# A change to a kernel

A Trainium2 kernel in Tile for eight cores. Each change is traced through the code before it is run; then its result is given, and at the end why.

## The inputs

From the reference program:

~~~python
D_MODEL = 1024
BATCH = 1
SEQ = 256
DEPTH = 2
HEAD_DIM = 64
D_MIX = D_MODEL
DN_HEADS = 6
DN_WIDTH = DN_HEADS * HEAD_DIM
FX_HEADS = 6
FX_WIDTH = FX_HEADS * HEAD_DIM
POOL_GROUPS = 4
POOL_WIDTH = D_MIX - DN_WIDTH - FX_WIDTH
POOL_GROUP_DIM = POOL_WIDTH // POOL_GROUPS
POOL_WINDOWS = (2, 4, 8, 16)
CONV_WIDTH = 4
DN_CHUNK = 64
FX_BLOCK = 128
D_FF = 2816
N_EXPERTS = 8
TOP_K = 2
D_FF_EXPERT = 1536
N_DENSE = (DEPTH + 1) // 2
N_MOE = DEPTH // 2
EPS = 1e-6
N_IN = 4 * DN_WIDTH + 2 * DN_HEADS + 3 * FX_WIDTH + FX_HEADS + POOL_WIDTH
kernel_name = 'hybrid_deltanet_fox_pool_moe'
F32 = jnp.float32
_drawn_inputs = setup_float32
def setup_float32(seed: int = 0) -> dict:
    key = jax.random.key(0)
    ks = list(jax.random.split(key, 32))
    counter = [0]
    def nk():
        counter[0] += 1
        return ks[counter[0] - 1]
    def nrm(shape, scale):
        return scale * jax.random.normal(nk(), shape, F32)
    def gain(shape):
        return 1.0 + nrm(shape, 0.05)
    L = DEPTH
    x = nrm((BATCH, SEQ, D_MODEL), 1.0)
    norm1 = gain((L, D_MODEL))
    w_in = nrm((L, D_MODEL, N_IN), D_MODEL ** -0.5)
    dn_conv = nrm((L, CONV_WIDTH, 3 * DN_WIDTH), CONV_WIDTH ** -0.5)
    dn_a_log = jnp.log(jax.random.uniform(nk(), (L, DN_HEADS), F32, 1.0, 16.0))
    dt0 = jnp.exp(jax.random.uniform(nk(), (L, DN_HEADS), F32, math.log(1e-3), math.log(1e-1)))
    dn_dt_bias = dt0 + jnp.log(-jnp.expm1(-dt0))
    dn_onorm = gain((L, HEAD_DIM))
    fx_qnorm = gain((L, HEAD_DIM))
    fx_knorm = gain((L, HEAD_DIM))
    fx_f_bias = 2.0 + nrm((L, FX_HEADS), 0.5)
    pool_w = nrm((L, POOL_GROUPS, POOL_GROUP_DIM, POOL_GROUP_DIM), POOL_GROUP_DIM ** -0.5)
    pool_scale = 1.0 + nrm((L, POOL_WIDTH), 0.1)
    w_out = nrm((L, D_MIX, D_MODEL), 0.5 * D_MIX ** -0.5)
    norm2 = gain((L, D_MODEL))
    ffn_gate = nrm((N_DENSE, D_MODEL, D_FF), D_MODEL ** -0.5)
    ffn_up = nrm((N_DENSE, D_MODEL, D_FF), D_MODEL ** -0.5)
    ffn_down = nrm((N_DENSE, D_FF, D_MODEL), 0.5 * D_FF ** -0.5)
    router = nrm((N_MOE, D_MODEL, N_EXPERTS), D_MODEL ** -0.5)
    moe_gate = nrm((N_MOE, N_EXPERTS, D_MODEL, D_FF_EXPERT), D_MODEL ** -0.5)
    moe_up = nrm((N_MOE, N_EXPERTS, D_MODEL, D_FF_EXPERT), D_MODEL ** -0.5)
    moe_down = nrm((N_MOE, N_EXPERTS, D_FF_EXPERT, D_MODEL), 0.5 * D_FF_EXPERT ** -0.5)
    return {'x': x, 'norm1': norm1, 'w_in': w_in, 'dn_conv': dn_conv, 'dn_a_log': dn_a_log,
            'dn_dt_bias': dn_dt_bias, 'dn_onorm': dn_onorm, 'fx_qnorm': fx_qnorm, 'fx_knorm': fx_knorm,
            'fx_f_bias': fx_f_bias, 'pool_w': pool_w, 'pool_scale': pool_scale, 'w_out': w_out,
            'norm2': norm2, 'ffn_gate': ffn_gate, 'ffn_up': ffn_up, 'ffn_down': ffn_down,
            'router': router, 'moe_gate': moe_gate, 'moe_up': moe_up, 'moe_down': moe_down}
def setup_float32(seed=0):
    import zlib
    import numpy as np
    out = dict(_drawn_inputs(seed))
    spreads = {}
    factors = {'fx_qnorm': 3.781, 'fx_knorm': 3.669}
    for name, (base, spread) in spreads.items():
        noise = np.random.default_rng([zlib.crc32(name.encode()), seed]).standard_normal(out[name].shape)
        drawn = base * np.exp(spread * noise) if base else spread * noise
        out[name] = __import__('jax').numpy.asarray(drawn.astype(out[name].dtype))
    for name, factor in factors.items():
        out[name] = (out[name] * factor).astype(out[name].dtype)
    return out
def setup_inputs():
    return {k: jnp.asarray(v).astype(jnp.bfloat16) for k, v in setup_float32(0).items()}
~~~

## The kernel

This version passes the check below. Parts that the changes do not touch are left out, as marked.

~~~python
import contextlib
import concourse.bass as bass
from concourse import mybir
F32 = mybir.dt.float32
BF = mybir.dt.bfloat16
I32 = mybir.dt.int32
AF = mybir.ActivationFunctionType
OP = mybir.AluOpType
AX = mybir.AxisListType
ET = mybir.EngineType
GROUPS = [list(range(8))]
AX8 = ("core_a", "core_b", "hbm")
EPS = 1e-6
NEG = -1.0e30
CLAMP = 40.0
LNEXP = "natural_log_exp_and_others"
def input_shard_spec():
    return {
        "w_out": (None, None, AX8),
        "ffn_gate": (None, None, AX8),
        "ffn_up": (None, None, AX8),
        "ffn_down": (None, AX8, None),
        "router": (None, AX8, None),
        "moe_gate": (None, AX8, None, None),
        "moe_up": (None, AX8, None, None),
        "moe_down": (None, AX8, None, None),
    }
def kernel(tc, ins, outs):
    nc = tc.nc
    with (
        tc.sbuf_pool(name="const", bufs=1) as cp,
        tc.sbuf_pool(name="work", bufs=1) as wp,
        tc.psum_pool(name="psum", bufs=2) as pp,
        nc.allow_low_precision("bf16 operands with fp32 accumulation"),
    ):
        with tc.manual_schedule(engines={ET.PE, ET.Activation, ET.DVE, ET.Pool}):
            _body(tc, nc, ins, outs[0], cp, wp, pp)
def _body(tc, nc, ins, out, cp, wp, pp):
    V, A, G, PE, SP = nc.vector, nc.scalar, nc.gpsimd, nc.tensor, nc.sync
    mm = PE.matmul
    def ct(shape, dt, name):
        return cp.tile(shape, dt, name=name)
    def wt(shape, dt, name, bufs=1):
        return wp.tile(shape, dt, name=name, tag=name, bufs=bufs)
    def ps(tag, shape, dt=F32):
        return pp.tile(shape, dt, name="ps_" + tag, tag=tag)
    TAGS = ("pj", "c0", "c1", "fx")
    def rng(v, lo, hi):
        return nc.s_assert_within(v, lo, hi, skip_runtime_bounds_check_because="function of the core index in range(8)")
    def off(eng):
        pid = eng.partition_id()
        is6 = rng(eng.snap((pid * 43) >> 8), 0, 1)
        is7 = rng(eng.snap((pid + 1) >> 3), 0, 1)
        h = rng(eng.snap(pid - is6 - is7), 0, 5)
        return pid, is6, is7, h
    def spin(n, rhs=None, tag="pj"):
        w = 512 if rhs is None else 256
        p = ps(tag, [128, 512])
        for i in range(n):
            mm(p[:, 0:w], lhsT=warm[:, 0:128], rhs=warm[:] if rhs is None else rhs,
               start=True, stop=True)
    warm = ct([128, 512], BF, "warm")
# ... lines 63 to 65 left out
    A.dma_start(out=stg0[:], in_=ins["norm1"][0].rearrange("(k p) -> k p", p=128))
    A.preload_act_table_set(LNEXP)
    xtok = cp.tile([128, 2, 1024], BF, name="xtok", tag="ag", bufs=3)
# ... lines 69 to 72 left out
    for l in range(2):
        W3.append(cp.tile([128, 8, 3, 128], BF, name=f"W3_{l}", tag=f"W3_{l}"))
# ... lines 75 to 77 left out
    def load_wab(l, e):
        e.dma_start(out=wab[:, l, :, 0:12], in_=wv[l][:, :, 1536:1548])
        e.dma_start(out=wab[:, l, :, 12:18], in_=wv[l][:, :, 2700:2706])
    load_wab(0, A)
    pb3 = ct([70, 3, 12], BF, "pb3")
    def load_pb3():
      for j, nm in enumerate(("dn_dt_bias", "dn_a_log", "fx_f_bias")):
        SP.dma_start(out=pb3[64:70, j, :], in_=ins[nm].rearrange("l h -> (l h)").unsqueeze(0).to_broadcast([6, 12]))
    pid, is6, is7, h = off(SP)
    def load_w3(l, b):
        if b == 0:
            o1 = h * 64 + is6 * (2706 - 320) + is7 * 128
            o2 = h * 64 + 1548 + is6 * (2770 - 1868) + is7 * 128
        else:
            o1 = h * 64 + 384 * b
            o2 = h * 64 + 1548 + 384 * b
        SP.dma_start(out=W3[l][:, :, b, 0:64], in_=wv[l][:, :, bass.ds(rng(SP.snap(o1), 0, 2898), 64)])
        SP.dma_start(out=W3[l][:, :, b, 64:128], in_=wv[l][:, :, bass.ds(rng(SP.snap(o2), 0, 2898), 64)])
    def load_w4(l):
        SP.dma_start(out=W4[l][:, :, 0:64], in_=wv[l][:, :, bass.ds(h * 64 + 1152, 64)])
# ... lines 98 to 120 left out
    def load_wo(l):
        wo = ins["w_out"][l]
        SP.dma_start(out=Wo[0:64, l, 0:6, :], in_=wo[0:384, :].rearrange("(k p) c -> p k c", p=64))
        SP.dma_start(out=Wo[64:128, l, 0:6, :], in_=wo[384:768, :].rearrange("(k p) c -> p k c", p=64))
        SP.dma_start(out=Wo[:, l, 6:8, :], in_=wo[768:1024, :].rearrange("(k p) c -> p k c", p=128))
# ... lines 126 to 144 left out
    def load_moe(k):
        SP.dma_start(out=Mg[:, k:k + 2, :], in_=mg[:, k:k + 2, :])
        SP.dma_start(out=Mu[:, k:k + 2, :], in_=mu[:, k:k + 2, :])
    load_moe(0)
    def load_moe_mid():
        V.memset(Mg[0:1, 2:6:2, 0:1], 0.0)
        V.memset(Mu[0:1, 2:6:2, 0:1], 0.0)
        load_moe(2)
        load_moe(4)
    def load_moe_rest():
        V.memset(Mg[0:1, 6, 0:1], 0.0)
        V.memset(Mu[0:1, 6, 0:1], 0.0)
        V.memset(Md[0:1, 0:12:4, 0:1], 0.0)
        load_moe(6)
        for k in range(0, 12, 4):
            SP.dma_start(out=Md[:, k:k + 4, :], in_=md[:, k:k + 4, :])
# ... lines 161 to 167 left out
    R = slice(64, 70)
    clampt = ct([128, 1], F32, "clampt")
# ... lines 170 to 172 left out
    G.affine_select(out=e6[R, :], in_=e6[R, :], pattern=[[-1, 6]], compare_op=OP.is_equal,
                    fill=0.0, base=0, channel_multiplier=1)
    keep = ct([70, 256], BF, "keep")
    G.memset(keep[R, :], 1.0)
    TLF = ct([128, 128], F32, "TLF")
    xrow = ct([128, 3, 256], F32, "xrow")
    bcol = ct([128, 1], F32, "bcol")
    G.memset(bcol[:], 0.0)
    for t in (TLF,):
        G.memset(t[:], 0.0)
        G.memset(t[R, :], 1.0)
    onesr = ct([128, 128], F32, "onesr")
    G.memset(onesr[:], 1.0 / (16 * 1024))
    tab = ct([128, 4, 8], F32, "tab")
    G.memset(tab[:], 0.0)
    G.memset(tab[:, 0, 0:6], 1.0)
    G.memset(tab[64:128, 1, :], 1.0)
# ... lines 190 to 203 left out
    ident = ct([128, 128], BF, "ident")
# ... lines 205 to 209 left out
    mF = ct([128, 128], BF, "mF")
# ... lines 211 to 216 left out
    def ecol(i):
        return e6[R, i:i + 1]
    rc_ = ct([70, 16], F32, "rc_")
    def rcol(i):
        return rc_[R, i:i + 1]
# ... lines 222 to 240 left out
    V.tensor_scalar(nhsel[:], hsel, -0.5, None, OP.mult)
    def rsqrt(o, i, scale=1.0, post=-0.5):
        A.activation(o, i, AF.Ln, bias=epst[0:o.shape[0], :], scale=scale)
        A.activation(o, o, AF.Exp, scale=post)
    xT0 = cp.tile([128, 8, 256], BF, name="xT0", tag="ag", bufs=3)
    gT = ct([128, 8], F32, "gT")
    pg0 = ps("pj", [128, 8], BF)
    PE.transpose(pg0[:], stg0[:], ident[0:8, 0:8])
    V.tensor_copy(gT[:], pg0[:])
    junk = cp.tile([128, 8, 128], BF, name="junk", tag="agh", bufs=4)
# ... lines 251 to 266 left out
    def w4_cols(l):
        for j, (c0, s0) in enumerate(((hv, 0), (hv + 6, 1), (hv + 12, 2))):
            V.tensor_copy(W4[l][:, :, 64 + s0:70:3], wab[:, l, :, bass.ds(c0, 1)].to_broadcast([128, 8, 2]))
# ... lines 270 to 274 left out
    pr0 = ps("fx", [128, 256])
# ... lines 276 to 279 left out
    def first_r():
        return r0
# ... lines 282 to 295 left out
    def rscales():
        for l in range(2):
            V.tensor_scalar(rcol(13 + l), ea[R, l:l + 1], ecol(0), None, OP.mult)
            V.tensor_scalar(rcol(11 + l), rcol(13 + l), -1.0, None, OP.mult)
            V.tensor_scalar(rcol(6 + l), ea[R, l:l + 1], ecol(3), -1.0, OP.mult, OP.mult)
            V.tensor_tensor(rcol(6 + l), rcol(6 + l), fb[R, :], OP.add)
# ... lines 302 to 314 left out
    def conv_cols():
        p = ps("c1", [64, 24], BF)
        PE.transpose(p[:], stgA[:], ident[0:24, 0:24])
        V.tensor_copy(sA_[:], p[:])
    def conv_diags(l):
        for b in (1, 0, 2):
            r = b * 8 + l * 4
            G.tensor_tensor(cdiag[:, r:r + 4, :], ident[0:64, 0:64].unsqueeze(1).to_broadcast([64, 4, 64]),
                            sA_[:, r:r + 4].unsqueeze(2).to_broadcast([64, 4, 64]), OP.mult)
    sT = ct([128, 12], F32, "sT")
    pls_ = ct([128, 2], F32, "pls_")
# ... lines 326 to 329 left out
    def pool_consts():
        G.memset(icnt[:], 1.0)
        G.tensor_scalar(icnt[:], icnt[:], ic16[:, 15:16], None, OP.mult)
        G.tensor_copy(icnt[:, 0:16], ic16[:])
    def late_params():
        p = ps("c0", [128, 12], BF)
        PE.transpose(p[:], stag[0:12, :], ident[0:12, 0:12])
        V.tensor_copy(sT[:], p[:])
        V.tensor_scalar(sT[64:128, 0:2], sT[64:128, 0:2], 0.125, None, OP.mult)
        V.memset(sT[0:64, 0:2], 0.125)
        V.memset(sT[0:64, 2:4], 1.0)
        V.tensor_scalar(onq[:], sT[0:64, 4:6], hsel[0:64, :], None, OP.mult)
        V.tensor_scalar(pls_[:], sT[:, 6:8], psel[:], None, OP.mult)
    def residual():
        pr = ps("c0", [128, 256])
        for b in range(2):
            mm(pr[:, b * 128:(b + 1) * 128], lhsT=xtok[:, b, bass.ds(pidp * 128, 128)], rhs=ident[:],
               start=True, stop=True)
        A.copy(res0[:], pr[:])
# ... lines 349 to 352 left out
    def moe_consts():
        G.tensor_scalar(io1[:], io_i[:], 1.0, None, OP.add)
        G.tensor_scalar(tri[:], io_i[:], io_pf[:], None, OP.is_ge)
        G.memset(onesb[:], 1.0)
        G.tensor_copy(Wr[:], Wrb[:])
    def exchange(sends, name):
        with multi([d for d, *_ in sends]) as send:
            for d, src, kind, pat in sends:
                send(d, src, kind, pat)
# ... lines 362 to 365 left out
            def send(d, src, kind, pat):
                sem = sems.pop(0)
                inc = cc.remote_dma_broadcast_einops(d[:], src, remote_sem=sem, **{kind: pat})
                pend.append((sem, inc, d))
            def wait():
                for sem, inc, d in pend:
                    cc.wait_inc(sem, inc, acquire=[d[:]])
                pend.clear()
# ... lines 374 to 376 left out
    def agtile(name):
        return cp.tile([128, 8, 256], BF, name=name, tag="ag", bufs=3)
    def allgather(src, name):
        dst = agtile(name)
        exchange([(dst, src, "repeat", "R p f -> S p R f")], name)
        return dst
    def share_x(res, gcol, name):
        xs = wt([128, 256], BF, "xs")
        V.tensor_scalar(xs[:], res[:], gcol, None, OP.mult)
        sq = wt([128, 256], BF, "sqs")
        A.activation(sq[:], res[:], AF.Square)
        p = ps("fx", [16, 256])
        mm(p[:], lhsT=ones16[:], rhs=sq[:], start=True, stop=True)
        ssr = wt([16, 256], F32, "ssr")
        V.tensor_copy(ssr[:], p[:])
        spin(3)
        spin(8, xs[:])
        dst = agtile(name)
        ssa = wt([128, 256], F32, "ssa")
        exchange([(dst, xs[:], "repeat", "R p f -> S p R f"),
                  (ssa, ssr[:], "repeat", "R p f -> S (R p) f")], name)
        return dst, ssa
    def row_rms(ssa):
        p = ps("fx", [128, 256])
        mm(p[:], lhsT=onesr[:], rhs=ssa[:], start=True, stop=True)
        r = wt([128, 256], F32, "r")
        rsqrt(r[:], p[:])
        return r
    D = slice(0, 64)
    H = slice(64, 128)
    JB = ((0, 256, 0), (256, 128, 128))
    def mixer(l, xT, rfun):
        pad = wt([128, 3, 260], BF, "pad")
        G.memset(pad[:, :, 0:4], 0.0)
        if l:
            r = rfun()
        p4 = ps("pj", [70, 256])
        for k in range(8):
            mm(p4[:], lhsT=W4[l][:, k, :], rhs=xT[:, k, :], start=(k == 0), stop=(k == 7))
        if l == 0:
            conv_cols()
            conv_diags(0)
            r = rfun()
        t4 = wt([70, 256], F32, "t4")
        V.tensor_tensor(t4[:], p4[:], r[0:70, :], OP.mult)
        rx = wt([70, 256], F32, "rx")
        ra = wt([70, 256], F32, "ra")
        A.activation(ra[R, :], t4[R, :], AF.Abs, scale=rcol(2), bias=rcol(4 + l))
        A.activation(ra[R, :], ra[R, :], AF.Exp, scale=-1.0)
        A.activation(ra[R, :], ra[R, :], AF.Ln, bias=1.0)
        sz = wt([64, 256], F32, "sz")
        G.tensor_scalar(sz[:], t4[D, :], -CLAMP, None, OP.max)
        qk = wt([128, 2, 256], BF, "qk")
        vT = wt([128, 256], BF, "vT")
        val = wt([70, 256], F32, "val")
        XR, XL, XLb = (xrow[:, i, :] for i in range(3))
        pj = {}
        def proj(b, tag):
            pj[b] = ps(tag, [128, 256])
            for k in range(8):
                mm(pj[b][:], lhsT=W3[l][:, k, b, :], rhs=xT[:, k, :], start=(k == 0), stop=(k == 7))
        def scaled(b):
            V.tensor_tensor(pad[:, b, 4:260], pj[b][:], r[:], OP.mult)
        pc = {}
        sk = wt([64, 256], F32, "sk")
        cl = wt([64, 2, 256], F32, "cl")
        sg = wt([64, 2, 256], F32, "sg")
        def conv(b, tag):
            pc[b] = ps(tag, [64, 256])
            for tau in range(4):
                mm(pc[b][:], lhsT=cdiag[:, b * 8 + l * 4 + tau, :], rhs=pad[D, b, 1 + tau:257 + tau],
                   start=(tau == 0), stop=(tau == 3))
        def sig(t, i, src=None):
            A.activation(t, t if src is None else src, AF.Ln if i == 1 else AF.Exp, **(
                dict(bias=1.0) if i == 1 else dict(scale=-1.0)))
        def clamped(t, b):
            V.tensor_scalar(t, pc[b][:], -CLAMP, None, OP.max)
        proj(1, "pj")
        scaled(1)
        G.tensor_copy(qk[H, 1, :], pad[H, 1, 4:260])
        V.tensor_scalar(rx[R, :], t4[R, :], rcol(2), rcol(4 + l), OP.mult, OP.add)
        proj(0, "c0")
        conv(1, "fx")
        scaled(0)
        G.tensor_copy(qk[H, 0, :], pad[H, 0, 4:260])
# ... lines 462 to 466 left out
        for i in range(3):
            sig(sk[:], i)
        V.scalar_tensor_tensor(rx[R, :], rx[R, :], 0.0, ra[R, :], OP.max, OP.add)
        V.tensor_tensor_scan(val[R, :], keep[R, :], rx[R, :], 0.0, OP.mult, OP.add)
        proj(2, "c1")
        conv(0, "fx")
        A.activation(XR[R, :], val[R, :], AF.Identity, scale=rcol(6 + l), bias=rcol(8))
        V.tensor_scalar(XLb[R, :], val[R, :], rcol(11 + l), rcol(15), OP.mult, OP.add)
        sqk = wt([128, 2, 256], BF, "sqk")
        V.tensor_tensor(qk[D, 1, :], sk[:], pc[1][:], OP.mult)
        V.tensor_tensor(sqk[:, 1, :], qk[:, 1, :], qk[:, 1, :], OP.mult)
        scaled(2)
        V.tensor_scalar(XL[R, :], val[R, :], rcol(11 + l), rcol(9), OP.mult, OP.add)
        clamped(cl[:, 0, :], 0)
        if l == 0:
            pool_consts()
            late_params()
        Z = 16
        xp = wt([128, Z + 256], F32, "xp")
        G.memset(xp[:, 0:Z], 0.0)
        G.tensor_copy(xp[:, Z:], pad[:, 0, 4:260])
        sA = wt([128, Z + 256], F32, "sA")
        tA = wt([128, Z + 256], F32, "tA")
        G.memset(sA[:, 0:1], 0.0)
        G.tensor_tensor(sA[:, 1:], xp[:, 1:], xp[:, 0:Z + 255], OP.add)
        for w, c in ((2, 1), (4, 2), (8, 3)):
            G.tensor_scalar(tA[:, w:], sA[:, 0:Z + 256 - w], sel[:, c:c + 1], None, OP.mult)
            G.tensor_tensor(sA[:, w:], sA[:, w:], tA[:, w:], OP.add)
        G.tensor_tensor(sA[:, Z:], sA[:, Z:], icnt[:], OP.mult)
        yp = wt([128, 256], BF, "yp")
        G.tensor_tensor(yp[:], sA[:, Z:], xp[:, Z:], OP.subtract)
        def expo_mat(x_, lhs, js=(0, 1)):
            for j in js:
                c0, n, i0 = JB[j]
                mm(x_[:, c0:c0 + n], lhsT=lhs[:, 128 * j:128 * j + 128], rhs=XR[:, i0:i0 + n], start=True, stop=False)
                mm(x_[:, c0:c0 + 128], lhsT=ident[:], rhs=mP[:], start=False, stop=True)
        EA = wt([128, 512], BF, "EA")
        EP = wt([128, 384], BF, "EP")
        rn = wt([128, 2, 256], F32, "rn")
        qn = wt([128, 2, 256], BF, "qn")
        spin(2, tag="c0")
        XA = ps("c0", [128, 512])
        expo_mat(XA, XLb, (0,))
        pn1 = ps("pj", [128, 256])
        mm(pn1[:], lhsT=bd[:], rhs=sqk[:, 1, :], start=True, stop=True)
        expo_mat(XA, XLb, (1,))
        conv(2, "fx")
        clamped(cl[:, 1, :], 2)
        XP = ps("fx", [128, 512])
        expo_mat(XP, XL)
        rsqrt(rn[:, 1, :], pn1[:])
        A.activation(EA[:, 0:384], XA[:, 0:384], AF.Exp)
        V.scalar_tensor_tensor(qn[:, 1, :], qk[:, 1, :], sT[:, 2 + l:3 + l], rn[:, 1, :], OP.mult, OP.mult)
        KK = ps("pj", [128, 512])
        for j, (c0, n, i0) in enumerate(JB):
            mm(KK[:, c0:c0 + n], lhsT=qn[D, 1, 128 * j:128 * j + 128], rhs=qn[D, 1, i0:i0 + n], start=True, stop=True)
        for i in range(3):
            sig(sg[:], i, cl[:] if i == 0 else None)
        def diag(t):
            return t.rearrange("p (a b) -> p a b", a=2)[:, :, 0:128]
        def lm(i):
            return lmask[:, i, :].unsqueeze(1).to_broadcast([128, 2, 128])
        Sl = wt([128, 3, 2, 128], BF, "Sl")
        EA0 = wt([128, 2, 128], BF, "EA0")
        V.tensor_tensor(EA0[:], diag(EA[:]), lm(0), OP.mult)
        V.tensor_tensor(Sl[:, 0], diag(KK[:]), EA0[:], OP.mult)
        S = wt([128, 2, 256], BF, "S")
        Sf = S[:].rearrange("p a b -> p (a b)")
        V.scalar_tensor_tensor(Sf[:, 0:384], KK[:, 0:384], -1.0, EA[:, 0:384], OP.mult, OP.mult)
        def masked(i):
            V.tensor_tensor(Sl[:, i], S[:, :, 0:128], lm(i), OP.mult)
        if l == 0:
# ... lines 539 to 541 left out
        PT = wt([128, 2, 256], BF, "PT")
        Vf = wt([128, 2, 64], BF, "Vf")
        Rv = wt([128, 2, 64], BF, "Rv")
        beta = wt([128, 2], F32, "beta")
        pe = wt([128, 2, 256], BF, "pe")
        nmx = wt([128, 2], F32, "nmx")
        rs = wt([128, 2], F32, "rs")
        rd = wt([128, 2, 128], BF, "rd")
        FT = wt([128, 3, 128], BF, "FT")
        plm = wt([128, 256], F32, "plm")
        snd = wt([128, 256], BF, "snd")
        gz = wt([64, 256], F32, "gz")
        L10 = wt([128, 128], BF, "L10")
        sc = [None, None]
        st = {}
        def scores(qb):
            n = 128 * (qb + 1)
            p = ps("fx", [128, 256])
            mm(p[:, 0:n], lhsT=TLF[:], rhs=XR[:, 0:n], start=True, stop=False)
            mm(p[:, n - 128:n], lhsT=ident[:], rhs=mF[:], start=False, stop=False)
            mm(p[:, 0:n], lhsT=qn[H, 0, 128 * qb:128 * qb + 128], rhs=qn[H, 1, 0:n], start=False, stop=True)
            sc[qb] = p
        def rowmax(qb):
            n = 128 * (qb + 1)
            V.tensor_reduce(nmx[:, qb:qb + 1], sc[qb][:, 0:n], AX.X, OP.max, negate=True)
        def expo(qb):
            n = 128 * (qb + 1)
            A.activation(pe[:, qb, 0:n], sc[qb][:, 0:n], AF.Exp, bias=nmx[:, qb:qb + 1], accum_out=rs[:, qb:qb + 1])
        def norm(qb):
            V.reciprocal(rs[:, qb:qb + 1], rs[:, qb:qb + 1])
            V.tensor_scalar(rd[:, qb, :], ident[:], rs[:, qb:qb + 1], None, OP.mult)
        def after_0():
            masked(2)
            pb = ps("fx", [128, 2])
            for j in range(2):
                mm(pb[:, j:j + 1], lhsT=XR[:, 128 * j:128 * j + 128], rhs=bcol[:], start=True, stop=True)
            st["pb"] = pb
        def after_a1():
            A.activation(beta[:], st["pb"][:], AF.Exp)
            sig(sz[:], 0)
            V.tensor_tensor(qk[D, 0, :], sg[:, 0, :], cl[:, 0, :], OP.mult)
            V.tensor_tensor(sqk[:, 0, :], qk[:, 0, :], qk[:, 0, :], OP.mult)
            G.tensor_tensor(vT[D], sg[:, 1, :], cl[:, 1, :], OP.mult)
            G.tensor_copy(vT[H], pad[H, 2, 4:260])
        def after_b1():
            pn0 = ps("pj", [128, 256])
            mm(pn0[:], lhsT=bd[:], rhs=sqk[:, 0, :], start=True, stop=True)
            A.activation(rn[:, 0, :], pn0[:], AF.Ln, bias=epst[:])
            p = ps("pj", [128, 128], BF)
            PE.transpose(p[:], S[:, 0, 128:256], ident[:])
            V.tensor_copy(L10[:], p[:])
        def after_c1():
            A.activation(rn[:, 0, :], rn[:, 0, :], AF.Exp, scale=-0.5)
            ptv = ps("pj", [128, 2, 128], BF)
            for j in range(2):
                PE.transpose(ptv[:, j, :], vT[:, 128 * j:128 * j + 128], ident[:])
            for j in range(2):
                V.tensor_scalar(Rv[:, j, :], ptv[:, j, 0:64], beta[:, j:j + 1], None, OP.mult)
            st["ptv"] = ptv
        def after_d1():
            V.scalar_tensor_tensor(qn[:, 0, :], qk[:, 0, :], sT[:, l:l + 1], rn[:, 0, :], OP.mult, OP.mult)
            A.activation(EP[:], XP[:, 0:384], AF.Exp)
            A.copy(Vf[:], st["ptv"][:, :, 64:128])
            QK = ps("pj", [128, 512])
            for j, (c0, n, i0) in enumerate(JB):
                mm(QK[:, c0:c0 + n], lhsT=qn[D, 1, 128 * j:128 * j + 128], rhs=qn[D, 0, i0:i0 + n],
                   start=True, stop=True)
            st["QK"] = QK
        def after_a2():
            scores(1)
            V.tensor_tensor(PT[:].rearrange("p a b -> p (a b)")[:, 0:384], st["QK"][:, 0:384], EP[:], OP.mult)
            sig(sz[:], 1)
        def after_b2():
            scores(0)
            rowmax(1)
            sig(sz[:], 2)
            G.tensor_tensor(gz[:], sz[:], t4[D, :], OP.mult)
            st["py"] = ps("pj", [128, 256])
            mm(st["py"][:], lhsT=pw[:, l, :], rhs=yp[:], start=True, stop=True)
        def after_c2():
            expo(1)
            rowmax(0)
        def after_d2():
            expo(0)
            norm(1)
        def stage(n, build, name, bufs=1):
            out_ = []
            for d in range(2):
                p = ps(f"c{d}", [128, n, 128])
                build(p, d)
                t = wt([128, n, 128], BF, f"{name}{d}", bufs)
                (V.tensor_copy if d == 0 else A.copy)(t[:], p[:])
                out_.append(t)
            return out_
        def acc(o, *terms):
            for i, (a_, b_) in enumerate(terms):
                mm(o, lhsT=a_, rhs=b_, start=(i == 0), stop=(i == len(terms) - 1))
        I_ = ident[:]
        masked(1)
        def b0(p, d):
            acc(p[:, 1, :], (I_, I_), (Sl[:, 0, d, :], I_))
            acc(p[:, 0, :], (I_, I_), (I_, Sl[:, 0, d, :]))
        T = stage(2, b0, "xy", 2)
        after_0()
        for g, hooks in ((1, (after_a1, after_b1, after_c1, after_d1)), (2, (after_a2, after_b2, after_c2, after_d2))):
            def ba(p, d):
                acc(p[:, 0, :], (Sl[:, g, d, :], T[d][:, 1, :]))
                acc(p[:, 1, :], (T[d][:, 1, :], Sl[:, g, d, :]))
            E1 = stage(2, ba, "e")
            hooks[0]()
            def bb(p, d):
                e, et = E1[d][:, 0, :], E1[d][:, 1, :]
                acc(p[:, 0, :], (et, e))
                acc(p[:, 1, :], (e, et))
                acc(p[:, 2, :], (I_, T[d][:, 0, :]), (e, T[d][:, 0, :]))
            E2 = stage(3, bb, "f")
            hooks[1]()
            def bc(p, d):
                e, et, ft = (E2[d][:, i, :] for i in range(3))
                acc(p[:, 0, :], (et, e))
                acc(p[:, 1, :], (I_, ft), (e, ft))
            E4 = stage(2, bc, "g")
            hooks[2]()
            def bd_(p, d):
                e, gt = E4[d][:, 0, :], E4[d][:, 1, :]
                acc(p[:, 0, :], (I_, gt), (e, gt))
                if g == 1:
                    acc(p[:, 1, :], (gt, I_), (gt, e))
            T = stage(2 if g == 1 else 1, bd_, "xy" if g == 1 else "xz", 2 if g == 1 else 1)
            hooks[3]()
        U = wt([128, 2, 64], BF, "U")
        pu = ps("c0", [128, 64])
        mm(pu[:], lhsT=T[0][:, 0, :], rhs=Rv[:, 0, :], start=True, stop=True)
        V.tensor_copy(U[:, 0, :], pu[:])
        pw_ = ps("c1", [128, 128])
        mm(pw_[:], lhsT=L10[:], rhs=T[1][:, 0, :], start=True, stop=True)
        WT = wt([128, 128], BF, "WT")
        A.copy(WT[:], pw_[:])
        pu = ps("c0", [128, 64])
        mm(pu[:], lhsT=T[1][:, 0, :], rhs=Rv[:, 1, :], start=True, stop=False)
        mm(pu[:], lhsT=WT[:], rhs=U[:, 0, :], start=False, stop=True)
        V.tensor_copy(U[:, 1, :], pu[:])
        A.activation(plm[:], st["py"][:], AF.Copy, scale=pls_[:, l:l + 1])
        pos_ = [ps("pj", [64, 128]) for _ in range(2)]
        mm(pos_[0][:], lhsT=U[:, 0, :], rhs=PT[:, 0, 0:128], start=True, stop=True)
        mm(pos_[1][:], lhsT=U[:, 0, :], rhs=PT[:, 0, 128:256], start=True, stop=False)
        norm(0)
        def fox():
            ppt = ps("fx", [128, 3, 128])
            for i, (qb, k0) in enumerate(((0, 0), (1, 0), (1, 128))):
                mm(ppt[:, i, :], lhsT=pe[:, qb, k0:k0 + 128], rhs=rd[:, qb, :], start=True, stop=True)
            A.copy(FT[:], ppt[:])
            pf = ps("fx", [128, 256])
            mm(pf[H, :], lhsT=Vf[:, 0, :], rhs=FT[:, 0:2, :].rearrange("p a b -> p (a b)"), start=True, stop=False)
            mm(pf[H, 128:256], lhsT=Vf[:, 1, :], rhs=FT[:, 2, :], start=False, stop=True)
            st["pf"] = pf
        osq = wt([64, 256], BF, "osq")
        og = wt([64, 256], F32, "sk")
        rno = wt([70, 256], F32, "ra")[0:64, :]
        A.activation(osq[:, 0:128], pos_[0][:], AF.Square)
        mm(pos_[1][:], lhsT=U[:, 1, :], rhs=PT[:, 1, 0:128], start=False, stop=True)
        pn2 = [ps(t, [64, 128]) for t in ("c0", "c1")]
        mm(pn2[0][:], lhsT=bd2[:], rhs=osq[:, 0:128], start=True, stop=True)
# ... lines 705 to 713 left out
                V.scalar_tensor_tensor(snd[H], st["pf"][H], hsel[H], plm[H], OP.mult, OP.add)
# ... lines 715 to 720 left out
    def wout(l, o, res, name):
        p = ps("c0", [128, 256])
        for k in range(8):
            mm(p[:], lhsT=Wo[:, l, k, :], rhs=o[:, k, :], start=(k == 0), stop=(k == 7))
        nres = ct([128, 256], F32, name)
        V.tensor_tensor(nres[:], p[:], res[:], OP.add)
        return nres
# ... lines 728 to 731 left out
    xT, ssa = share_x(res1, sT[:, 10:11], "xg1")
    moe_consts()
    hid = wt([128, 3, 256], BF, "hid")
    c0 = 0
    r = None
    for j, n in enumerate((128, 128, 96)):
        pg = ps("pj", [128, 256])
        pu = ps("c0", [128, 256])
        for k in range(8):
            mm(pg[0:n], lhsT=Wg[:, k, c0:c0 + n], rhs=xT[:, k, :], start=(k == 0), stop=(k == 7))
        if r is None:
            r = row_rms(ssa)
            A.preload_act_table_set("silu_and_others")
        for k in range(8):
# ... lines 746 to 758 left out
    parts = [cp.tile([128, 8, 128], BF, name=f"part{t}", tag="agh", bufs=4) for t in range(2)]
    rcs = [cp.tile([128, 8, 128], BF, name=f"rc0{t}", tag="agh", bufs=4) for t in range(2)]
    pds = {}
    def down(t, c0, js):
        if js[0] == 0:
            pds[t, c0] = ps({(0, 0): "c1", (0, 4): "fx", (1, 0): "pj", (1, 4): "c0"}[t, c0], [128, 4, 128])
        for j in js:
            n = (128, 128, 96)[j]
            for c in range(4):
                mm(pds[t, c0][:, c, :], lhsT=Wd[0:n, j, 128 * (c0 + c):128 * (c0 + c) + 128],
                   rhs=hid[0:n, j, 128 * t:128 * t + 128], start=(j == 0 and c == 0), stop=(j == 2 and c == 3))
    with multi(rcs) as send:
# ... lines 771 to 784 left out
        p = ps(("c0", "c1")[t], [128, 128])
# ... lines 786 to 788 left out
    xT, ssa = share_x(res2, sT[:, 9:10], "xg2")
# ... lines 790 to 792 left out
    CAP = 96
# ... lines 794 to 800 left out
    pls = ps("pj", [128, 2, 9])
# ... lines 802 to 807 left out
    x6 = cp.tile([128, 8, 2, 128], BF, name="x6", tag="ag", bufs=3)
    with multi([l6, x6]) as send:
        send(l6, lgs[:].rearrange("p a b -> p (a b)"), "repeat", "R p f -> S p R f")
        ptx = ps("c1", [128, 2, 128], BF)
# ... lines 812 to 831 left out
    pcs = ps("fx", [128, 3])
# ... lines 833 to 847 left out
    late = cp.tile([128, 8, 3, 128], BF, name="late", tag="W3_0")
# ... lines 849 to 851 left out
    def token_major():
        prt = ps("fx", [128, 2, 128])
        for b in range(2):
            mm(prt[:, b, :], lhsT=res3[:, 128 * b:128 * b + 128], rhs=identf[:], start=True, stop=True)
        A.copy(resT[:], prt[:].rearrange("p a b -> p (a b)"))
    def gates():
        V.tensor_tensor(d3[:, :, 0:1], mine[:], m8[:, :, 0:1], OP.subtract)
        V.tensor_tensor(d3[:, :, 1:2], m8[:, :, 1:2], m8[:, :, 0:1], OP.subtract)
        for b in range(2):
            A.activation(d3[:, b, :], d3[:, b, :], AF.Exp, scale=rcl[:, b:b + 1])
        V.tensor_scalar(den[:], d3[:, :, 1:2], 1.0, None, OP.add)
        V.reciprocal(den[:], den[:])
        V.tensor_tensor(gate[:].unsqueeze(2), d3[:, :, 0:1], den[:], OP.mult)
        V.tensor_tensor(gate[:], gate[:], inm[:], OP.mult)
    def expert(base):
# ... lines 867 to 871 left out
        for b in range(2):
            V.tensor_scalar(Pm[:, b, :], io1[:, 0:CAP], po_[:, b:b + 1], mr[:, b:b + 1], OP.is_equal, OP.mult)
        xgs = wt([128, 8, CAP], BF, "xgs")
        for q in range(2):
            p = ps(("pj", "c0")[q], [128, 4, CAP])
            for k in range(4):
                for b in range(2):
                    mm(p[:, k, :], lhsT=x6[:, 4 * q + k, b, :], rhs=Pm[:, b, :], start=(b == 0), stop=(b == 1))
            (A.copy if q else V.tensor_copy)(xgs[:, 4 * q:4 * q + 4, :], p[:])
        if not base:
            gates()
# ... lines 883 to 886 left out
        PgT = wt([CAP, 2, 128], BF, "PgT")
        hm = latef[:, 0:12 * CAP].rearrange("p (a b) -> p a b", a=12)
        ym = latef[:, 1536:2560]
        for j in range(0, 12, 2):
            pg = ps("pj", [128, 2, CAP])
            pu = ps("c0", [128, 2, CAP])
            for w_, p in ((Mg, pg), (Mu, pu)):
                for i in range(2):
                    for k in range(8):
# ... lines 896 to 901 left out
                ppg = ps("fx", [CAP, 2, 128], BF)
# ... lines 903 to 909 left out
        for q in range(2):
            p = ps(("c1", "fx")[q], [CAP, 512])
# ... lines 912 to 916 left out
            else:
                V.tensor_copy(ym[0:CAP, 0:512], p[:])
        for b in range(2):
            pq = []
            for q in range(2):
                p = ps(("pj", "c0")[q], [128, 4, 128])
                mm(p[:].rearrange("p a b -> p (a b)"), lhsT=PgT[:, b, :], rhs=ym[0:CAP, 512 * q:512 * q + 512],
                   start=True, stop=True)
                pq.append(p)
            yield pq
    pms = [cp.tile([128, 8, 128], BF, name=f"pm{b}", tag="agh", bufs=4) for b in range(2)]
    rcs = [cp.tile([128, 8, 128], BF, name=f"rc1{b}", tag="agh", bufs=4) for b in range(2)]
    fin = ct([128, 2, 128], BF, "fin")
    fo_t = cp.tile([128, 8, 3, 128], BF, name="fo_t", tag="W3_1")
# ... lines 931 to 945 left out
            p = ps(("c1", "fx")[b], [128, 128])
# ... lines 947 to 953 left out
~~~

## The check

Each version is built for the chip and then run in the instruction-level simulator with its race detector on. The run must end, and the outputs must be finite and agree with the reference within bounds. A version can fail by a data race, a semaphore race, a deadlock, NaN or inf, wrong values, a read of memory that it has not written, or a refusal by the build. The simulator fills memory that was never written with NaN and refuses most reads of bytes that still belong to an earlier tile. Tile gives a tile its slot at its first write; tiles of one tag take their slots in the order in which the code first writes them, while other ready work may be reordered; a deadlock over slots is found when the kernel is built.

## Change 1, to the kernel above

~~~diff
--- before.py
+++ after.py
@@ -43,8 +43,7 @@
     def wt(shape, dt, name, bufs=1):
         return wp.tile(shape, dt, name=name, tag=name, bufs=bufs)
     def ps(tag, shape, dt=F32):
-        return pp.tile(shape, dt, name="ps_" + tag, tag=tag)
-    TAGS = ("pj", "c0", "c1", "fx")
+        return pp.tile(shape, dt, name="ps_" + tag, tag=tag, bufs=1 if tag in ("c0", "c1") else 2)
     def rng(v, lo, hi):
         return nc.s_assert_within(v, lo, hi, skip_runtime_bounds_check_because="function of the core index in range(8)")
     def off(eng):
@@ -183,6 +182,8 @@
         G.memset(t[R, :], 1.0)
     onesr = ct([128, 128], F32, "onesr")
     G.memset(onesr[:], 1.0 / (16 * 1024))
+    onesh = ct([128, 128], BF, "onesh")
+    G.memset(onesh[:], 1.0 / (16 * 1024))
     tab = ct([128, 4, 8], F32, "tab")
     G.memset(tab[:], 0.0)
     G.memset(tab[:, 0, 0:6], 1.0)
@@ -387,18 +388,18 @@
         A.activation(sq[:], res[:], AF.Square)
         p = ps("fx", [16, 256])
         mm(p[:], lhsT=ones16[:], rhs=sq[:], start=True, stop=True)
-        ssr = wt([16, 256], F32, "ssr")
+        ssr = wt([16, 256], BF, "ssr")
         V.tensor_copy(ssr[:], p[:])
         spin(3)
         spin(8, xs[:])
         dst = agtile(name)
-        ssa = wt([128, 256], F32, "ssa")
+        ssa = wt([128, 256], BF, "ssa")
         exchange([(dst, xs[:], "repeat", "R p f -> S p R f"),
                   (ssa, ssr[:], "repeat", "R p f -> S (R p) f")], name)
         return dst, ssa
     def row_rms(ssa):
         p = ps("fx", [128, 256])
-        mm(p[:], lhsT=onesr[:], rhs=ssa[:], start=True, stop=True)
+        mm(p[:], lhsT=onesh[:], rhs=ssa[:], start=True, stop=True)
         r = wt([128, 256], F32, "r")
         rsqrt(r[:], p[:])
         return r
@@ -408,10 +409,10 @@
     def mixer(l, xT, rfun):
         pad = wt([128, 3, 260], BF, "pad")
         G.memset(pad[:, :, 0:4], 0.0)
-        if l:
-            r = rfun()
         p4 = ps("pj", [70, 256])
         for k in range(8):
+            if l and k == 4:
+                r = rfun()
             mm(p4[:], lhsT=W4[l][:, k, :], rhs=xT[:, k, :], start=(k == 0), stop=(k == 7))
         if l == 0:
             conv_cols()
@@ -426,6 +427,7 @@
         A.activation(ra[R, :], ra[R, :], AF.Ln, bias=1.0)
         sz = wt([64, 256], F32, "sz")
         G.tensor_scalar(sz[:], t4[D, :], -CLAMP, None, OP.max)
+        gz = wt([64, 256], F32, "gz")
         qk = wt([128, 2, 256], BF, "qk")
         vT = wt([128, 256], BF, "vT")
         val = wt([70, 256], F32, "val")
@@ -439,8 +441,9 @@
             V.tensor_tensor(pad[:, b, 4:260], pj[b][:], r[:], OP.mult)
         pc = {}
         sk = wt([64, 256], F32, "sk")
-        cl = wt([64, 2, 256], F32, "cl")
-        sg = wt([64, 2, 256], F32, "sg")
+        vc = wt([64, 256], F32, "vc")
+        sv = wt([64, 256], F32, "sv")
+        sq = wt([64, 256], F32, "sq")
         def conv(b, tag):
             pc[b] = ps(tag, [64, 256])
             for tau in range(4):
@@ -451,6 +454,8 @@
                 dict(bias=1.0) if i == 1 else dict(scale=-1.0)))
         def clamped(t, b):
             V.tensor_scalar(t, pc[b][:], -CLAMP, None, OP.max)
+        for i in range(3):
+            sig(sz[:], i)
         proj(1, "pj")
         scaled(1)
         G.tensor_copy(qk[H, 1, :], pad[H, 1, 4:260])
@@ -469,15 +474,17 @@
         V.scalar_tensor_tensor(rx[R, :], rx[R, :], 0.0, ra[R, :], OP.max, OP.add)
         V.tensor_tensor_scan(val[R, :], keep[R, :], rx[R, :], 0.0, OP.mult, OP.add)
         proj(2, "c1")
-        conv(0, "fx")
+        conv(0, "sx")
         A.activation(XR[R, :], val[R, :], AF.Identity, scale=rcol(6 + l), bias=rcol(8))
         V.tensor_scalar(XLb[R, :], val[R, :], rcol(11 + l), rcol(15), OP.mult, OP.add)
         sqk = wt([128, 2, 256], BF, "sqk")
         V.tensor_tensor(qk[D, 1, :], sk[:], pc[1][:], OP.mult)
+        scaled(2)
         V.tensor_tensor(sqk[:, 1, :], qk[:, 1, :], qk[:, 1, :], OP.mult)
-        scaled(2)
         V.tensor_scalar(XL[R, :], val[R, :], rcol(11 + l), rcol(9), OP.mult, OP.add)
-        clamped(cl[:, 0, :], 0)
+        A.activation(sq[:], pc[0][:], AF.Relu, bias=clampt[D, :])
+        A.activation(sq[:], sq[:], AF.Exp, scale=-1.0, bias=clampt[D, :])
+        sig(sq[:], 1)
         if l == 0:
             pool_consts()
             late_params()
@@ -489,6 +496,8 @@
         tA = wt([128, Z + 256], F32, "tA")
         G.memset(sA[:, 0:1], 0.0)
         G.tensor_tensor(sA[:, 1:], xp[:, 1:], xp[:, 0:Z + 255], OP.add)
+        G.tensor_copy(vT[H], pad[H, 2, 4:260])
+        G.tensor_tensor(gz[:], sz[:], t4[D, :], OP.mult)
         for w, c in ((2, 1), (4, 2), (8, 3)):
             G.tensor_scalar(tA[:, w:], sA[:, 0:Z + 256 - w], sel[:, c:c + 1], None, OP.mult)
             G.tensor_tensor(sA[:, w:], sA[:, w:], tA[:, w:], OP.add)
@@ -511,17 +520,17 @@
         mm(pn1[:], lhsT=bd[:], rhs=sqk[:, 1, :], start=True, stop=True)
         expo_mat(XA, XLb, (1,))
         conv(2, "fx")
-        clamped(cl[:, 1, :], 2)
+        clamped(vc[:], 2)
         XP = ps("fx", [128, 512])
-        expo_mat(XP, XL)
+        expo_mat(XP, XL, (0,))
         rsqrt(rn[:, 1, :], pn1[:])
         A.activation(EA[:, 0:384], XA[:, 0:384], AF.Exp)
         V.scalar_tensor_tensor(qn[:, 1, :], qk[:, 1, :], sT[:, 2 + l:3 + l], rn[:, 1, :], OP.mult, OP.mult)
         KK = ps("pj", [128, 512])
         for j, (c0, n, i0) in enumerate(JB):
             mm(KK[:, c0:c0 + n], lhsT=qn[D, 1, 128 * j:128 * j + 128], rhs=qn[D, 1, i0:i0 + n], start=True, stop=True)
-        for i in range(3):
-            sig(sg[:], i, cl[:] if i == 0 else None)
+        sig(sq[:], 2)
+        sig(sv[:], 0, vc[:])
         def diag(t):
             return t.rearrange("p (a b) -> p a b", a=2)[:, :, 0:128]
         def lm(i):
@@ -550,17 +559,17 @@
         FT = wt([128, 3, 128], BF, "FT")
         plm = wt([128, 256], F32, "plm")
         snd = wt([128, 256], BF, "snd")
-        gz = wt([64, 256], F32, "gz")
         L10 = wt([128, 128], BF, "L10")
         sc = [None, None]
         st = {}
-        def scores(qb):
+        def scores(qb, early):
             n = 128 * (qb + 1)
-            p = ps("fx", [128, 256])
-            mm(p[:, 0:n], lhsT=TLF[:], rhs=XR[:, 0:n], start=True, stop=False)
-            mm(p[:, n - 128:n], lhsT=ident[:], rhs=mF[:], start=False, stop=False)
-            mm(p[:, 0:n], lhsT=qn[H, 0, 128 * qb:128 * qb + 128], rhs=qn[H, 1, 0:n], start=False, stop=True)
-            sc[qb] = p
+            if early:
+                sc[qb] = ps("sx", [128, 256])
+                mm(sc[qb][:, 0:n], lhsT=TLF[:], rhs=XR[:, 0:n], start=True, stop=False)
+                mm(sc[qb][:, n - 128:n], lhsT=ident[:], rhs=mF[:], start=False, stop=False)
+            else:
+                mm(sc[qb][:, 0:n], lhsT=qn[H, 0, 128 * qb:128 * qb + 128], rhs=qn[H, 1, 0:n], start=False, stop=True)
         def rowmax(qb):
             n = 128 * (qb + 1)
             V.tensor_reduce(nmx[:, qb:qb + 1], sc[qb][:, 0:n], AX.X, OP.max, negate=True)
@@ -571,59 +580,60 @@
             V.reciprocal(rs[:, qb:qb + 1], rs[:, qb:qb + 1])
             V.tensor_scalar(rd[:, qb, :], ident[:], rs[:, qb:qb + 1], None, OP.mult)
         def after_0():
-            masked(2)
+            V.tensor_tensor(qk[D, 0, :], sq[:], pc[0][:], OP.mult)
+            V.tensor_tensor(sqk[:, 0, :], qk[:, 0, :], qk[:, 0, :], OP.mult)
+            sig(sv[:], 1)
             pb = ps("fx", [128, 2])
             for j in range(2):
                 mm(pb[:, j:j + 1], lhsT=XR[:, 128 * j:128 * j + 128], rhs=bcol[:], start=True, stop=True)
             st["pb"] = pb
         def after_a1():
-            A.activation(beta[:], st["pb"][:], AF.Exp)
-            sig(sz[:], 0)
-            V.tensor_tensor(qk[D, 0, :], sg[:, 0, :], cl[:, 0, :], OP.mult)
-            V.tensor_tensor(sqk[:, 0, :], qk[:, 0, :], qk[:, 0, :], OP.mult)
-            G.tensor_tensor(vT[D], sg[:, 1, :], cl[:, 1, :], OP.mult)
-            G.tensor_copy(vT[H], pad[H, 2, 4:260])
-        def after_b1():
             pn0 = ps("pj", [128, 256])
             mm(pn0[:], lhsT=bd[:], rhs=sqk[:, 0, :], start=True, stop=True)
+            sig(sv[:], 2)
+            A.activation(beta[:], st["pb"][:], AF.Exp)
             A.activation(rn[:, 0, :], pn0[:], AF.Ln, bias=epst[:])
+            masked(2)
+        def after_b1():
+            V.tensor_tensor(vT[D], sv[:], vc[:], OP.mult)
+            expo_mat(XP, XL, (1,))
+            A.activation(rn[:, 0, :], rn[:, 0, :], AF.Exp, scale=-0.5)
             p = ps("pj", [128, 128], BF)
             PE.transpose(p[:], S[:, 0, 128:256], ident[:])
             V.tensor_copy(L10[:], p[:])
         def after_c1():
-            A.activation(rn[:, 0, :], rn[:, 0, :], AF.Exp, scale=-0.5)
+            V.scalar_tensor_tensor(qn[:, 0, :], qk[:, 0, :], sT[:, l:l + 1], rn[:, 0, :], OP.mult, OP.mult)
+            A.activation(EP[:], XP[:, 0:384], AF.Exp)
             ptv = ps("pj", [128, 2, 128], BF)
             for j in range(2):
                 PE.transpose(ptv[:, j, :], vT[:, 128 * j:128 * j + 128], ident[:])
+            st["ptv"] = ptv
+            scores(0, True)
+        def after_d1():
+            scores(1, False)
             for j in range(2):
-                V.tensor_scalar(Rv[:, j, :], ptv[:, j, 0:64], beta[:, j:j + 1], None, OP.mult)
-            st["ptv"] = ptv
-        def after_d1():
-            V.scalar_tensor_tensor(qn[:, 0, :], qk[:, 0, :], sT[:, l:l + 1], rn[:, 0, :], OP.mult, OP.mult)
-            A.activation(EP[:], XP[:, 0:384], AF.Exp)
+                V.tensor_scalar(Rv[:, j, :], st["ptv"][:, j, 0:64], beta[:, j:j + 1], None, OP.mult)
             A.copy(Vf[:], st["ptv"][:, :, 64:128])
+        def after_a2():
+            scores(0, False)
+            rowmax(1)
             QK = ps("pj", [128, 512])
             for j, (c0, n, i0) in enumerate(JB):
                 mm(QK[:, c0:c0 + n], lhsT=qn[D, 1, 128 * j:128 * j + 128], rhs=qn[D, 0, i0:i0 + n],
                    start=True, stop=True)
             st["QK"] = QK
-        def after_a2():
-            scores(1)
-            V.tensor_tensor(PT[:].rearrange("p a b -> p (a b)")[:, 0:384], st["QK"][:, 0:384], EP[:], OP.mult)
-            sig(sz[:], 1)
         def after_b2():
-            scores(0)
-            rowmax(1)
-            sig(sz[:], 2)
-            G.tensor_tensor(gz[:], sz[:], t4[D, :], OP.mult)
+            expo(1)
+            rowmax(0)
             st["py"] = ps("pj", [128, 256])
             mm(st["py"][:], lhsT=pw[:, l, :], rhs=yp[:], start=True, stop=True)
         def after_c2():
-            expo(1)
-            rowmax(0)
-        def after_d2():
             expo(0)
             norm(1)
+            V.tensor_tensor(PT[:].rearrange("p a b -> p (a b)")[:, 0:384], st["QK"][:, 0:384], EP[:], OP.mult)
+        def after_d2():
+            norm(0)
+            A.activation(plm[:], st["py"][:], AF.Copy, scale=pls_[:, l:l + 1])
         def stage(n, build, name, bufs=1):
             out_ = []
             for d in range(2):
@@ -632,12 +642,15 @@
                 t = wt([128, n, 128], BF, f"{name}{d}", bufs)
                 (V.tensor_copy if d == 0 else A.copy)(t[:], p[:])
                 out_.append(t)
+            for _ in range(2):
+                mm(KK[:, 384:512], lhsT=warm[:, 0:128], rhs=warm[:, 0:128], start=True, stop=True)
             return out_
         def acc(o, *terms):
             for i, (a_, b_) in enumerate(terms):
                 mm(o, lhsT=a_, rhs=b_, start=(i == 0), stop=(i == len(terms) - 1))
         I_ = ident[:]
         masked(1)
+        scores(1, True)
         def b0(p, d):
             acc(p[:, 1, :], (I_, I_), (Sl[:, 0, d, :], I_))
             acc(p[:, 0, :], (I_, I_), (I_, Sl[:, 0, d, :]))
@@ -669,6 +682,16 @@
                     acc(p[:, 1, :], (gt, I_), (gt, e))
             T = stage(2 if g == 1 else 1, bd_, "xy" if g == 1 else "xz", 2 if g == 1 else 1)
             hooks[3]()
+        def fox0():
+            ppt = ps("fx", [128, 3, 128])
+            for i, (qb, k0) in enumerate(((0, 0), (1, 0), (1, 128))):
+                mm(ppt[:, i, :], lhsT=pe[:, qb, k0:k0 + 128], rhs=rd[:, qb, :], start=True, stop=True)
+            A.copy(FT[:], ppt[:])
+        def fox():
+            pf = ps("fx", [128, 256])
+            mm(pf[H, :], lhsT=Vf[:, 0, :], rhs=FT[:, 0:2, :].rearrange("p a b -> p (a b)"), start=True, stop=False)
+            mm(pf[H, 128:256], lhsT=Vf[:, 1, :], rhs=FT[:, 2, :], start=False, stop=True)
+            st["pf"] = pf
         U = wt([128, 2, 64], BF, "U")
         pu = ps("c0", [128, 64])
         mm(pu[:], lhsT=T[0][:, 0, :], rhs=Rv[:, 0, :], start=True, stop=True)
@@ -681,20 +704,10 @@
         mm(pu[:], lhsT=T[1][:, 0, :], rhs=Rv[:, 1, :], start=True, stop=False)
         mm(pu[:], lhsT=WT[:], rhs=U[:, 0, :], start=False, stop=True)
         V.tensor_copy(U[:, 1, :], pu[:])
-        A.activation(plm[:], st["py"][:], AF.Copy, scale=pls_[:, l:l + 1])
+        fox0()
         pos_ = [ps("pj", [64, 128]) for _ in range(2)]
         mm(pos_[0][:], lhsT=U[:, 0, :], rhs=PT[:, 0, 0:128], start=True, stop=True)
         mm(pos_[1][:], lhsT=U[:, 0, :], rhs=PT[:, 0, 128:256], start=True, stop=False)
-        norm(0)
-        def fox():
-            ppt = ps("fx", [128, 3, 128])
-            for i, (qb, k0) in enumerate(((0, 0), (1, 0), (1, 128))):
-                mm(ppt[:, i, :], lhsT=pe[:, qb, k0:k0 + 128], rhs=rd[:, qb, :], start=True, stop=True)
-            A.copy(FT[:], ppt[:])
-            pf = ps("fx", [128, 256])
-            mm(pf[H, :], lhsT=Vf[:, 0, :], rhs=FT[:, 0:2, :].rearrange("p a b -> p (a b)"), start=True, stop=False)
-            mm(pf[H, 128:256], lhsT=Vf[:, 1, :], rhs=FT[:, 2, :], start=False, stop=True)
-            st["pf"] = pf
         osq = wt([64, 256], BF, "osq")
         og = wt([64, 256], F32, "sk")
         rno = wt([70, 256], F32, "ra")[0:64, :]
@@ -736,7 +749,7 @@
     r = None
     for j, n in enumerate((128, 128, 96)):
         pg = ps("pj", [128, 256])
-        pu = ps("c0", [128, 256])
+        pu = ps("sx", [128, 256])
         for k in range(8):
             mm(pg[0:n], lhsT=Wg[:, k, c0:c0 + n], rhs=xT[:, k, :], start=(k == 0), stop=(k == 7))
         if r is None:
@@ -761,7 +774,7 @@
     pds = {}
     def down(t, c0, js):
         if js[0] == 0:
-            pds[t, c0] = ps({(0, 0): "c1", (0, 4): "fx", (1, 0): "pj", (1, 4): "c0"}[t, c0], [128, 4, 128])
+            pds[t, c0] = ps({(0, 0): "c1", (0, 4): "fx", (1, 0): "pj", (1, 4): "sx"}[t, c0], [128, 4, 128])
         for j in js:
             n = (128, 128, 96)[j]
             for c in range(4):
@@ -873,7 +886,7 @@
             V.tensor_scalar(Pm[:, b, :], io1[:, 0:CAP], po_[:, b:b + 1], mr[:, b:b + 1], OP.is_equal, OP.mult)
         xgs = wt([128, 8, CAP], BF, "xgs")
         for q in range(2):
-            p = ps(("pj", "c0")[q], [128, 4, CAP])
+            p = ps(("pj", "sx")[q], [128, 4, CAP])
             for k in range(4):
                 for b in range(2):
                     mm(p[:, k, :], lhsT=x6[:, 4 * q + k, b, :], rhs=Pm[:, b, :], start=(b == 0), stop=(b == 1))
@@ -889,7 +902,7 @@
         ym = latef[:, 1536:2560]
         for j in range(0, 12, 2):
             pg = ps("pj", [128, 2, CAP])
-            pu = ps("c0", [128, 2, CAP])
+            pu = ps("sx", [128, 2, CAP])
             for w_, p in ((Mg, pg), (Mu, pu)):
                 for i in range(2):
                     for k in range(8):
@@ -919,7 +932,7 @@
         for b in range(2):
             pq = []
             for q in range(2):
-                p = ps(("pj", "c0")[q], [128, 4, 128])
+                p = ps(("pj", "sx")[q], [128, 4, 128])
                 mm(p[:].rearrange("p a b -> p (a b)"), lhsT=PgT[:, b, :], rhs=ym[0:CAP, 512 * q:512 * q + 512],
                    start=True, stop=True)
                 pq.append(p)
~~~

### Trace

1. The diff, hunk by hunk.
 - `ps`: "c0" and "c1" get one buffer, other tags two; `TAGS` is removed.
 - `onesh`: a new [128,128] BF constant, 256 bytes per partition.
 - `share_x`, `row_rms`: `ssr`, `ssa` become BF; the matmul uses `onesh`.
 - `mixer` head: for l = 1, `rfun()` moves between k = 3 and k = 4 of the `p4` group.
 - `gz` is created earlier; `cl`, `sg` give way to `vc`, `sv`, `sq`; the `sz` sigmoid runs early.
 - `conv(0)` goes to the new tag "sx"; `clamped(cl[:,0])` becomes a ScalarE Relu and Exp pair with `clampt`.
 - GpSimd takes `vT[H]` and `gz` before the pooling loop.
 - `XP` is filled in two parts: j = 0 early, j = 1 in `after_b1`.
 - `scores` splits into an early and a late half on "sx".
 - The hooks are redistributed: `QK` in `after_a2`, `py` in `after_b2`, `PT` in `after_c2`, `plm` in `after_d2`.
 - `stage` gains two matmuls into `KK[:, 384:512]`.
 - `fox0` is separated from `fox`.
 - Later "c0" tiles in the FFN and experts move to "sx".

2. PSUM space. Tags pj 2, c0 1, c1 1, fx 2, sx 2 give 8 tiles. The largest, [128,512] F32, is 2048 bytes, one bank. The Trainium skill's PSUM page gives 8 banks of 2 KiB per partition, so the total is exactly full. `ps` receives no other tag in the printed lines. Space closes.

3. Is `TAGS` still used? No printed line reads it apart from its definition. Lines left out might; nothing printed supports that.

4. `ssa`, `ssr` as BF. `mm(p[:], lhsT=onesh[:], rhs=ssa[:]...)` has both operands BF. `G.memset(onesh[:], 1.0 / (16 * 1024))` writes 2^-14, exact in BF. The sums of squares round to 8 bits in each of the contributions, which is a small relative error. The remote exchange moves equal types on both sides. This closes.

5. `rfun()` inside the open `p4` group. For l = 1, `row_rms` writes a "fx" tile, a different bank from `p4` on "pj". Its `start=True` clears bits only in its own bank, so `p4` goes on accumulating at k = 4. `r` is ready before `V.tensor_tensor(t4[:], p4[:], r[0:70, :], OP.mult)`. Whether the left-out lines give `rfun` for l = 1 is not printed, but its call was already there.

6. `sq` path: `A.activation(sq[:], pc[0][:], AF.Relu, bias=clampt[D, :])` then Exp with scale -1 and the same bias. If `clampt` holds CLAMP, this is exp(40 - max(x+40, 0)) = exp(-max(x,-40)), as before. `clampt`'s fill is in lines left out; the tile precedes this use. Then Ln(1+e) and Exp(-.) follow in order: `sig(sq[:], 1)`, `sig(sq[:], 2)`. The sigmoid multiplies `pc[0]` unclamped in `after_0`; below -40 the product is negligible. Values close.

7. `sv`: `sig(sv[:], 0, vc[:])`, 1 in `after_0`, 2 in `after_a1`, read in `after_b1`. `sz`: all three indices run after `G.tensor_scalar(sz[:], t4[D, :], -CLAMP...)`, and `gz` reads it later. Every write comes before its read; these operands are SBUF, so GpSimd is legal for `gz`.

8. `XP` in two parts. Part j = 0 writes columns 0:256; part j = 1 writes 256:384 with `start=True`. The skill's PSUM page says that flag clears bits, not data, so columns 0:256 survive. `A.activation(EP[:], XP[:, 0:384], AF.Exp)` comes in `after_c1`, after `after_b1`. Tag "fx" order: `pc[1]`, `pc[2]`, `XP`, `pb`. `pc[1]` frees at `V.tensor_tensor(qk[D, 1, :], sk[:], pc[1][:]...)`, `pc[2]` at `clamped(vc[:], 2)`, both earlier on DVE. "fx" closes up to `ppt`, which needs `XP` or `pb` free; both are read by then.

9. "sx" order: `pc[0]`, `sc[1]`, `sc[0]`. `sc[0]` is first written in `after_c1`; `pc[0]` is last read in `after_0`. Two slots suffice. The open group in `sc[1]` stays in its own bank until `scores(1, False)`, so no other start clears it.

10. "c0" and "c1" with one buffer. In `stage`, `p` on c0 is copied by DVE and `p` on c1 by ScalarE, then the next stage writes them. `XA` on c0 is read by `A.activation(EA...)` ahead of `b0`. `spin(2, tag="c0")` has no reader and is released after its own matmuls. `pw_` on c1 is read by `A.copy(WT...)`. Each wait is on earlier work; no cycle here.

11. "pj", two slots. Order of first writes in the printed lines of the mixer: `p4`, `pj[1]`, `pn1`, `KK`, `pn0`, transposed `p`, `ptv`, `QK`, `py`, then two `pos_`. `KK`'s last access must be found. Before the change it was the `Sf` product. Now each `stage` ends with
 `mm(KK[:, 384:512], lhsT=warm[:, 0:128], rhs=warm[:, 0:128], start=True, stop=True)`.
 There are nine stage calls: `b0`, four for g = 1, four for g = 2. `KK` therefore stays live to the end of the `bd_` stage of g = 2, and one "pj" slot is held all that time.

12. Does the remaining slot serve the others? `pn0` (`after_a1`): read by ScalarE Ln in the same hook; free. `p` in `after_b1`: copied to `L10` in the same hook; free. `ptv` (`after_c1`): read by `Rv` and `Vf` in `after_d1`; free. `QK` (`after_a2`): its reader is the `PT` product, now in `after_c2`. `py` is first written in `after_b2`, between the two. At that point the slots hold `KK` and `QK`, and `py` needs a third.

13. Can `QK` be released while PE stands at `py`? The kernel opens `tc.manual_schedule(engines={ET.PE, ET.Activation, ET.DVE, ET.Pool})`, so PE and DVE keep the order written. On DVE, after `rowmax(0)` in `after_b2` come the `bc` stage's `V.tensor_copy` into the "g0" tile, then `norm(1)`, then `PT`. That copy reads `p` on c0, filled by `bc` matmuls that PE has after `mm(st["py"][:], lhsT=pw[:, l, :], rhs=yp[:]...)`. So `py` waits for `PT`, `PT` is behind the copy, and the copy waits for PE past `py`. A cycle.

14. Can `KK` be released instead? Its next accesses are the tails of the `bc` and `bd_` stages of g = 2, also on PE after `py`. That is a second cycle. If slots were taken in strict rotation rather than from a free pool, the wait would come sooner: `p` in `after_b1` would want `KK`'s slot. Neither rule helps. In the code before, `PT` stood in `after_a2` and `KK` was finished before the stages, so two slots were enough; both supports are removed.

15. Remaining places. The `KK` matmuls write columns 384:512 while DVE reads 0:384 of `KK` for `Sf`; `masked(1)` depends on those reads, and same-bank tracking orders the pair. In the FFN, `pu` on "sx" and (1, 4) on "sx" share two slots with readers that are partly left out. The expert's pairs on "pj" and "sx" hold one each per q. None of this precedes the cycle in l = 0.

16. Forecast. The "pj" cycle is certain on each schedule that keeps the written PE and DVE order, and it arises in the first mixer call. Three tiles (`KK`, `QK`, `py`) need two slots. The expected result is a deadlock over slots, found at build. No other fault was found ahead of it.

Verdict before the run: it deadlocks (chance of passing: 4 in 100).

### Result

The version deadlocked.

~~~text
concourse.bass_interp.DeadlockException: Deadlock detected!
Tile ps_pj_680 (needed by I-681, InstMatmult from kernel.py::629) is waiting for a slot of tag 'pj' of pool 'psum' (bufs=2); all of that tag's slots are held by ps_pj_510, ps_pj_659.
If the tiles on a line above must be live at the same time, raise bufs= for their tag or give some of them another tag.
Core 0, ins I-683, InstMatmult from kernel.py::650 deadlocked waiting for instruction I-681, InstMatmult from kernel.py::629 to start in instruction I-683
Core 0, ins I-684, InstMatmult from kernel.py::650 deadlocked waiting for instruction I-683, InstMatmult from kernel.py::650 to start in instruction I-684
Core 0, ins I-685, InstMatmult from kernel.py::650 deadlocked waiting for instruction I-684, InstMatmult from kernel.py::650 to start in instruction I-685
Core 0, ins I-687, InstTensorCopy from kernel.py::643 deadlocked waiting for instruction I-685, InstMatmult from kernel.py::650 to complete in instruction I-687
Core 0, ins I-687, InstTensorCopy from kernel.py::643 deadlocked waiting for instruction I-683, InstMatmult from kernel.py::650 to complete in instruction I-687
Core 0, ins I-691, InstMatmult from kernel.py::650 deadlocked waiting for instruction I-689, InstMatmult from concourse/kernel
~~~

## Trying a fix

Steps 12 and 13 found it: `ps_pj_680` is `py` (line 629), holders `ps_pj_510` and `ps_pj_659` are `KK` and `QK`; I-687 is the copy ahead of `PT`. The message is cut after I-691. `py` needs a slot outside "pj"; "fx" keeps the hook order.

~~~diff
--- before.py
+++ after.py
@@ -626,5 +626,5 @@
             expo(1)
             rowmax(0)
-            st["py"] = ps("pj", [128, 256])
+            st["py"] = ps("fx", [128, 256])
             mm(st["py"][:], lhsT=pw[:, l, :], rhs=yp[:], start=True, stop=True)
         def after_c2():
~~~

At `py`, `pb` is already read by `beta` and `XP` by `EP`, so "fx" has room. `plm` reads `py` in `after_d2`, before `ppt` and `pf`. `KK` and `QK` fit the two "pj" slots and end before `pos_`. PSUM stays at eight banks. The risk is a left-out "fx" tile or a later fault on the single-buffered "c0" and "c1" or on "sx"; none shows in printed lines, so a pass is likely. Chance of passing: 86 in 100.

The patched version passed the check.

The run confirms that the build gets past the deadlock and that outputs agree; the patched version was not run on a chip. The patch cures the fault and adds no order in the printed lines: fillers, late `PT` and hook order stay. It gives up one "fx" slot from `py` until `plm` has read it. A slot outside "pj" is one way, not the only one: by the printed lines, moving `PT` ahead of `py` in `after_b2` would also release `QK` in time, untested. No run tested the other hunks alone.

## Why change 1 failed

The rule that decides the case: a slot is released only after its tile's last access, and a tile's first write waits for a slot of its own tag. Its second half comes from the slot rules of the check, its first from Tile's release of a tile, which depends on all its accessors. Before the change, `KK` had its last access ahead of the stages and `PT` stood in `after_a2`, so `QK` was finished before `py` was first written.

On a chip. The build stops while the instructions are being ordered, so no program exists and nothing reaches a chip.

The trace in hindsight. The forecast was right, and steps 11 to 13 decided it. Step 6 rested on the left-out fill of `clampt`, step 3 on unseen uses of `TAGS`, and step 15 on partly left-out readers of the "sx" pairs. The deadlock itself settles neither the `clampt` fill nor the readers of the "sx" pairs; the patched version keeps all three, and its simulator pass answers them for the check. The last sentence of step 15 is false for its first item: the `KK` reads for `Sl[:, 0]` and `Sf`, and the first matmuls into `KK[:, 384:512]`, stand ahead of `py` in the first mixer call. Only the FFN and expert items come after the cycle. The forecast does not change, because the pair of accesses is ordered, as that step says. Step 14's strict-rotation case was only a conditional: the build reached `py`, past `after_b1`, so it did not apply.

To carry over. When filler matmuls are aimed at an existing PSUM tile, or a tile's reader moves to a later hook, recount the live tiles of that tag at every first write in between, and follow the in-order engine queues to see whether either holder can still be released.
